# A change to a kernel

A Trainium2 kernel in Tile for eight cores. Each change is traced through the code before it is run; then its result is given, and at the end why.

## The inputs

From the reference program:

~~~python
D_MODEL = 2048
BATCH = 1
SEQ = 512
DEPTH = 1
CHUNK = 64
CONV_WIDTH = D_MODEL
CONV_K = 3
SSM_WIDTH = D_MODEL // 2
SSM_GROUP = 16
SSM_GROUPS = SSM_WIDTH // SSM_GROUP
SSM_STATE = 64
DT_MIN = 0.001
DT_MAX = 0.1
RMS_EPS = 1e-6
_SIZES = (CONV_WIDTH, CONV_WIDTH, CONV_WIDTH, CONV_WIDTH,
          SSM_WIDTH, SSM_WIDTH,
          D_MODEL, D_MODEL)
N_IN = int(sum(_SIZES))
SPLITS = tuple(int(s) for s in np.cumsum(_SIZES)[:-1])
kernel_name = "hybrid_conv_s5_gated_encoder"
_drawn_inputs = setup_float32
def setup_float32(seed: int = 0) -> dict:
    key = jax.random.key(0)
    ks = jax.random.split(key, 20)
    f32 = jnp.float32
    n = lambda k, shape, s: jax.random.normal(k, shape, f32) * s
    res_scale = 1.0 / math.sqrt(2.0 * DEPTH)
    G, P, c = SSM_GROUPS, SSM_STATE, SSM_GROUP
    a_im_base = math.pi * jnp.arange(P, dtype=f32)
    return {
        "x": n(ks[0], (BATCH, SEQ, D_MODEL), 1.0),
        "norm_g": 1.0 + n(ks[1], (DEPTH, D_MODEL), 0.02),
        "w_in": n(ks[2], (DEPTH, D_MODEL, N_IN), D_MODEL ** -0.5),
        "conv_w": n(ks[3], (DEPTH, CONV_K, CONV_WIDTH), CONV_K ** -0.5),
        "w_out_a": n(ks[4], (DEPTH, CONV_WIDTH, D_MODEL), CONV_WIDTH ** -0.5),
        "a_re": -0.5 + n(ks[5], (DEPTH, G, P), 0.01),
        "a_im": a_im_base + n(ks[6], (DEPTH, G, P), 0.01),
        "log_dt": jax.random.uniform(ks[7], (DEPTH, G), f32,
                                     math.log(DT_MIN), math.log(DT_MAX)),
        "b_re": n(ks[8], (DEPTH, G, P, c), (2.0 * c) ** -0.5),
        "b_im": n(ks[9], (DEPTH, G, P, c), (2.0 * c) ** -0.5),
        "c_re": n(ks[10], (DEPTH, G, c, P), (2.0 * P) ** -0.5),
        "c_im": n(ks[11], (DEPTH, G, c, P), (2.0 * P) ** -0.5),
        "d_skip": n(ks[12], (DEPTH, G, c), 1.0),
        "w_glu": n(ks[13], (DEPTH, SSM_WIDTH, SSM_WIDTH), SSM_WIDTH ** -0.5),
        "b_glu": n(ks[14], (DEPTH, SSM_WIDTH), 0.02),
        "w_out_b": n(ks[15], (DEPTH, SSM_WIDTH, D_MODEL), SSM_WIDTH ** -0.5),
        "w_o": n(ks[16], (DEPTH, D_MODEL, D_MODEL), D_MODEL ** -0.5 * res_scale),
        "final_g": 1.0 + n(ks[17], (D_MODEL,), 0.02),
    }
def setup_float32(seed=0):
    import zlib
    import numpy as np
    out = dict(_drawn_inputs(seed))
    spreads = {}
    factors = {'norm_g': 5.742,
     'a_re': 64.0,
     'a_im': 64.0,
     'log_dt': 64.0,
     'b_re': 64.0,
     'b_im': 64.0,
     'c_re': 64.0,
     'c_im': 64.0,
     'b_glu': 200.0,
     'final_g': 22.465,
     'd_skip': 4.719,
     'w_glu': 6.535,
     'w_out_b': 4.125}
    for name, (base, spread) in spreads.items():
        noise = np.random.default_rng([zlib.crc32(name.encode()), seed]).standard_normal(out[name].shape)
        drawn = base * np.exp(spread * noise) if base else spread * noise
        out[name] = __import__('jax').numpy.asarray(drawn.astype(out[name].dtype))
    for name, factor in factors.items():
        out[name] = (out[name] * factor).astype(out[name].dtype)
    return out
def setup_inputs():
    return {k: jnp.asarray(v).astype(jnp.bfloat16) for k, v in setup_float32(0).items()}
~~~

## The kernel

This version passes the check below.

~~~python
import math
import concourse.bass as bass
from concourse import mybir
from concourse.masks import make_identity
from concourse.replica_groups import CoreAddress, get_dma_mask_from_physical, logical_to_physical_core_id
BF = mybir.dt.bfloat16
F32 = mybir.dt.float32
U32 = mybir.dt.uint32
ALU = mybir.AluOpType
ACT = mybir.ActivationFunctionType
PSUM = bass.MemoryType.PSUM
ALL = ("core_a", "core_b", "hbm")
GROUPS = [list(range(8))]
MAGIC = 12602912.0
TWO_PI = 6.2831849
EPS = 1e-6
NL = 4
PARTS = (2, 4, 6)
AT = (0, 2, 6)
def input_shard_spec():
    return {
        "conv_w": (None, None, ALL),
        "w_out_a": (None, None, ALL),
        "a_re": (None, ALL, None),
        "a_im": (None, ALL, None),
        "log_dt": (None, ALL),
        "b_re": (None, ALL, None, None),
        "b_im": (None, ALL, None, None),
        "c_re": (None, ALL, None, None),
        "c_im": (None, ALL, None, None),
        "d_skip": (None, ALL, None),
        "w_glu": (None, None, ALL),
        "b_glu": (None, ALL),
        "w_out_b": (None, None, ALL),
        "w_o": (None, None, ALL),
        "final_g": (ALL,),
    }
def kernel(tc, ins, outs):
    nc = tc.nc
    V, S, P, T = nc.vector, nc.scalar, nc.gpsimd, nc.tensor
    with (
        tc.tile_pool(name="sb", bufs=1) as sb,
        tc.tile_pool(name="wk", bufs=2) as wk,
        tc.tile_pool(name="w8", bufs=5) as w8,
        tc.tile_pool(name="mm", bufs=5, space=PSUM) as mm,
        tc.tile_pool(name="aux", bufs=3, space=PSUM) as aux,
    ):
        ybAll = sb.tile([128, 8, 512], BF, name="ybAll")
        yb2All = sb.tile([128, 8, 512], BF, name="yb2All")
        yaAll = sb.tile([128, 2, 8, 512], BF, name="yaAll")
        MAx = sb.tile([128, 2, 8, 256], BF, name="MAx")
        MA = [ybAll[:].rearrange("p r n -> p (r n)")[:, t * 2048:(t + 1) * 2048].rearrange("p (r n) -> p r n", r=8) for t in range(2)]
        MA += [MAx[:, t] for t in range(2)]
        xT = sb.tile([128, NL, 512], BF, name="xT")
        Gx = sb.tile([128, 8, 262], BF, name="Gx")
        XGt = sb.tile([128, 6288], BF, name="XGt")
        XG = [XGt[:, a * 512:(a + n) * 512].rearrange("p (r k n) -> p r k n", r=8, n=64) for a, n in zip(AT, PARTS)]
        rbG = sb.tile([128, 8, 64], F32, name="rbG")
        g_ = lambda ap: ap.rearrange("p (r n) -> p r n", r=8)
        G = [g_(XGt[:, t * 2096:(t + 1) * 2096]) for t in range(3)] + [Gx[:]]
        shared = [XGt[:], rbG[:], ybAll[:], yb2All[:], yaAll[:], MAx[:], xT[:], Gx[:]]
        E = mybir.EngineType
        with (
            tc.collective(replica_groups=GROUPS, shared_outs=shared, sems=17) as cc,
            tc.manual_schedule(engines={E.PE, E.Activation, E.DVE, E.Pool, E.SP}),
        ):
            x = ins["x"][0]
            xv = x.rearrange("(j t) d -> j t d", t=4)
            w_in = ins["w_in"][0].rearrange("(k p) n -> p k n", p=128)
            rows = sb.tile([128, 128], BF, name="rows")
            ldt = sb.tile([36, 2], BF, name="ldt")
            xl = w8.tile([128, 4, 1024], BF, name="wseg")[:, :, 0:512]
            xw = w8.tile([128, 2, 2048], BF, name="wseg")[0:64, 0, :]
            wv = w8.tile([128, 16, 256], BF, name="wseg")
            wcg = w8.tile([128, 16, 256], BF, name="wseg")
            wuz = w8.tile([128, 16, 256], BF, name="wseg")
            wu, wz = wuz[:].rearrange("p (a k) n -> p a (k n)", a=2)[:, 0].rearrange("p (k n) -> p k n", n=128), \
                wuz[:].rearrange("p (a k) n -> p a (k n)", a=2)[:, 1].rearrange("p (k n) -> p k n", n=128)
            V.memset(rows[:], 0.0)
            S.dma_start(out=xl[:, :, 0:256], in_=xv[:, :, 0:256])
            S.dma_start(out=rows[0:16, :], in_=ins["norm_g"][0].rearrange("(k p) -> k p", p=128))
            pid = nc.sync.partition_id()
            nc.sync.dma_start(out=xw, in_=x[bass.ds(pid * 64, 64), :].rearrange("(j t) d -> t j d", t=4))
            def load_x(c):
                return nc.sync.dma_start(out=xl[:, :, c * 256:(c + 1) * 256], in_=xv[:, :, c * 256:(c + 1) * 256])
            def load_v(c):
                ks = slice(c * 4, (c + 1) * 4)
                return nc.sync.dma_start(out=wv[:, ks, :], in_=w_in[:, ks, bass.ds(pid * 256, 256)])
            def load_c(c):
                ks = slice(c * 4, (c + 1) * 4)
                return nc.sync.dma_start(out=wcg[:, ks, :], in_=w_in[:, ks, bass.ds(pid * 256 + 4096, 256)])
            def load_u(c):
                ks = slice(c * 4, (c + 1) * 4)
                return nc.sync.dma_start(out=wu[:, ks, :], in_=w_in[:, ks, bass.ds(pid * 128 + 8192, 128)])
            load_v(0)
            load_x(1)
            load_c(0)
            load_u(0)
            load_v(1)
            load_c(1)
            wrm = sb.tile([128, 512], BF, name="yb")
            V.memset(wrm[:], 0.0)
            pw_ = mm.tile([128, 512], F32, name="mt")
            for _ in range(6):
                T.matmul(pw_[:], lhsT=wrm[:, 0:128], rhs=wrm[:], start=True, stop=True)
            idf = sb.tile([128, 128], F32, name="idf")
            make_identity(nc, idf[:])
            idb = sb.tile([128, 128], BF, name="idb")
            V.tensor_copy(out=idb[:], in_=idf[:])
            P.dma_start(out=ldt[32:36, :], in_=ins["log_dt"][0].rearrange("(a b) -> a b", b=2))
            P.dma_start(out=rows[16:20, :], in_=ins["a_re"][0].rearrange("(a b) p -> a (b p)", b=2))
            P.dma_start(out=rows[20:24, :], in_=ins["a_im"][0].rearrange("(a b) p -> a (b p)", b=2))
            P.dma_start(out=rows[24:30, :], in_=ins["conv_w"][0].rearrange("k (i p) -> (k i) p", p=128))
            P.dma_start(out=rows[30:31, :], in_=ins["b_glu"][:, :])
            P.dma_start(out=rows[31:32, :], in_=ins["d_skip"].rearrange("o g c -> o (g c)"))
            Bn = sb.tile([128, 2, 4, 16], BF, name="Bn")
            Cn = sb.tile([128, 2, 2, 64], BF, name="Cn")
            def load_seg(off):
                t = w8.tile([128, 16, 256], BF, name="wseg")
                for ks in (slice(0, 8), slice(8, 16)):
                    nc.sync.dma_start(out=t[:, ks], in_=w_in[:, ks, bass.ds(pid * 256 + off, 256)])
                return t
            onesf = sb.tile([128, 128], F32, name="onesf")
            V.memset(onesf[:], 1.0)
            mh = sb.tile([128, 4], F32, name="mh")
            V.memset(mh[:], -0.5)
            epsc = sb.tile([128, 1], F32, name="epsc")
            V.memset(epsc[:], EPS)
            hpi = sb.tile([128, 1], F32, name="hpi")
            V.memset(hpi[:], TWO_PI / 4)
            sel = sb.tile([128, 128], F32, name="sel")
            for a in range(4):
                pr = slice(a * 32, (a + 1) * 32)
                V.tensor_copy(out=sel[pr, :].rearrange("p (b c) -> p b c", b=4),
                              in_=idf[pr, pr].unsqueeze(1).to_broadcast([32, 4, 32]))
            selb = sb.tile([128, 128], BF, name="selb")
            P.tensor_copy(out=selb[:], in_=sel[:])
            gm = sb.tile([128, 4], BF, name="gm")
            V.memset(gm[:], 0.0)
            for a in range(4):
                V.memset(gm[a * 32:(a + 1) * 32, a:a + 1], 1.0)
            png = aux.tile([128, 128], BF, name="ax")
            T.transpose(png[:, 0:16], rows[0:16, :], idb[0:16, 0:16])
            ng = sb.tile([128, 16], F32, name="ng")
            V.tensor_copy(out=ng[:], in_=png[:, 0:16])
            def xtr(k):
                pt = aux.tile([128, 512], BF, name="ax")
                for i in range(4):
                    T.transpose(pt[:, i * 128:(i + 1) * 128], xl[:, i, k * 128:(k + 1) * 128], idb[:])
                if k != 3:
                    V.tensor_scalar(out=xT[:, k, :], in0=pt[:], scalar1=ng[:, k:k + 1], scalar2=None, op0=ALU.mult)
                else:
                    S.activation(xT[:, k, :], pt[:], ACT.Copy, scale=ng[:, k:k + 1])
            ssq = sb.tile([64, 2], F32, name="ssq")
            rst = sb.tile([64, 1], F32, name="rst")
            rbo = sb.tile([128, 64], F32, name="rbo")
            rb = sb.tile([128, 512], F32, name="rb")
            rb2 = sb.tile([128, 512], F32, name="rb2")
            rbh = sb.tile([128, 512], BF, name="rbh")
            def s_ssq():
                for i in range(2):
                    jk = wk.tile([128, 2, 512], F32, name="jk")
                    S.activation(jk[0:64].rearrange("p a b -> p (a b)"), xw[:, i * 1024:(i + 1) * 1024], ACT.Square,
                                 accum_out=ssq[:, i:i + 1])
            def s_rstd():
                V.tensor_tensor(out=rst[:], in0=ssq[:, 0:1], in1=ssq[:, 1:2], op=ALU.add)
                V.tensor_scalar(out=rst[:], in0=rst[:], scalar1=1.0 / 2048.0, scalar2=EPS, op0=ALU.mult, op1=ALU.add)
                P.tensor_tensor(out=rst[:], in0=rst[:], in1=mh[0:64, 0:1], op=ALU.pow)
            dgs = sb.tile([128, 64], F32, name="dgs")
            P.memset(dgs[:], 0.0)
            def s_dg():
                V.tensor_scalar(out=dgs[0:64, :], in0=idf[0:64, 0:64], scalar1=rst[:], scalar2=None, op0=ALU.mult)
            def s_rbo():
                prb = aux.tile([128, 64], F32, name="ax")
                T.matmul(prb[:], lhsT=onesf[:], rhs=dgs[:], start=True, stop=True)
                V.tensor_copy(out=rbo[:], in_=prb[:])
                cc.remote_dma_broadcast_einops(rbG[:], rbo[:], remote_sem=cc.sems[10], repeat="R p f -> S p R f")
                cc.wait_inc(cc.sems[10], 16, acquire=[rbG[:]])
            xtr(0)
            xtr(1)
            s_ssq()
            pxo = aux.tile([128, 16 - NL, 64], BF, name="ax")
            for k in range(NL, 16):
                T.transpose(pxo[:, k - NL], xw[:, k * 128:(k + 1) * 128], idb[0:64, 0:64])
            xo_ = sb.tile([128, 16 - NL, 64], BF, name="xo_")
            def send_x(i):
                a, n = AT[i], PARTS[i]
                V.tensor_tensor(out=xo_[:, a:a + n], in0=pxo[:, a:a + n],
                                in1=ng[:, NL + a:NL + a + n].unsqueeze(2).to_broadcast([128, n, 64]), op=ALU.mult)
                cc.remote_dma_broadcast_einops(XG[i].rearrange("p r k n -> p r (k n)"), xo_[:, a:a + n].rearrange("p k n -> p (k n)"),
                                               remote_sem=cc.sems[XSEM[i]], repeat="R p f -> S p R f")
            XSEM = (8, 9, 15)
            send_x(0)
            send_x(1)
            sent = cc.last_trigger
            send_x(2)
            for i in range(3):
                cc.wait_inc(cc.sems[XSEM[i]], 16, acquire=[XG[i]])
            def behind_exchange():
                first = load_v(2)
                tc.add_manual_dep(first.ins, sent.ins.name,
                                  mybir.DependencyInfo(mybir.DependencyClass.Sync, mybir.DependencyReason.DATA), reason="exchange first")
                load_c(2)
                load_v(3)
                load_c(3)
                for c in (1, 2, 3):
                    load_u(c)
                wbg = load_seg(2048)
                nc.sync.dma_start(out=wz[:], in_=w_in[:, :, bass.ds(pid * 128 + 9216, 128)])
                wza = load_seg(6144)
                wglu = sb.tile([128, 8, 128], BF, name="wglu")
                nc.sync.dma_start(out=wglu[:], in_=ins["w_glu"][0].rearrange("(s p) e -> p s e", p=128))
                for r, nm in enumerate(("re", "im")):
                    P.dma_start(out=Cn[:, r, 0, :], in_=ins["c_" + nm][0].rearrange("g c p -> (g c) p"))
                for r, nm in enumerate(("re", "im")):
                    P.dma_start(out=Bn[:, r], in_=ins["b_" + nm][0].rearrange("(a b) p c -> (b p) a c", b=2))
                return wbg, wza, wglu
            jot = sb.tile([128, 128], F32, name="jot")
            P.iota(jot[:], pattern=[[1, 128]], base=0, channel_multiplier=0,
                   allow_small_or_imprecise_dtypes=True)
            Btz = sb.tile([128, 2, 4, 4, 2, 16], BF, name="Btz")
            P.memset(Btz[:], 0.0)
            CLb = sb.tile([128, 2, 4, 5, 2, 16], BF, name="CLb")
            P.memset(CLb[:], 0.0)
            D = sb.tile([128, 4, 4, 32], BF, name="D")
            P.memset(D[:], 0.0)
            SR = sb.tile([128, 4, 129], BF, name="SR")
            SI = sb.tile([128, 4, 129], BF, name="SI")
            P.memset(SR[:, :, 0:1], 0.0)
            P.memset(SI[:, :, 0:1], 0.0)
            def t4(name):
                return sb.tile([128, 4], F32, name=name)
            prm = sb.tile([128, 36], F32, name="prm")
            are, aim, ldc = prm[:, 16:20], prm[:, 20:24], prm[:, 32:36]
            cwc = lambda tap, i: prm[:, 24 + 2 * tap + i:25 + 2 * tap + i]
            dt, xr, th, nn, f1, f4 = (t4(n) for n in ("dt", "xr", "th", "nn", "f1", "f4"))
            den, fre, fim, tmp4, pr_ = (t4(n) for n in ("den", "fre", "fim", "tmp4", "pr_"))
            xt = sb.tile([128, 4, 5], F32, name="xt")
            ph5 = sb.tile([128, 4, 5], F32, name="ph5")
            sn5 = sb.tile([128, 4, 5], F32, name="sn5")
            cs5 = sb.tile([128, 4, 5], F32, name="cs5")
            sinj = sb.tile([128, 4, 128], F32, name="sinj")
            cosj = sb.tile([128, 4, 128], F32, name="cosj")
            D0 = sb.tile([128, 4, 128], F32, name="D0")
            bgl = sb.tile([128, 1], F32, name="bgl")
            Bb = sb.tile([128, 2, 4, 16], F32, name="Bb")
            BT = sb.tile([128, 2, 4, 128], BF, name="BT")
            Cz = sb.tile([128, 2, 4, 16], F32, name="Cz")
            dg32 = sb.tile([128, 4, 32], F32, name="dg32")
            fl = lambda t: t[:].rearrange("p a b -> p (a b)")
            def s_params():
                V.tensor_copy(out=rows[32:36, :].rearrange("a (b p) -> a b p", b=2),
                              in_=ldt[32:36, :].unsqueeze(2).to_broadcast([4, 2, 64]))
                ppr = aux.tile([128, 128], BF, name="ax")
                T.transpose(ppr[:], rows[:], idb[:])
                V.tensor_copy(out=prm[:, 16:36], in_=ppr[:, 16:36])
                V.tensor_scalar(out=bgl[:], in0=prm[:, 30:31], scalar1=0.5, scalar2=None, op0=ALU.mult)
                V.tensor_scalar(out=gm[:], in0=gm[:], scalar1=prm[:, 31:32], scalar2=None, op0=ALU.mult)
            def s_dskip():
                pd = aux.tile([128, 4], F32, name="ax")
                T.matmul(pd[:], lhsT=selb[:], rhs=gm[:], start=True, stop=True)
                V.tensor_tensor(out=dg32[:], in0=sel[:, 0:32].unsqueeze(1).to_broadcast([128, 4, 32]),
                                in1=pd[:].unsqueeze(2).to_broadcast([128, 4, 32]), op=ALU.mult)
            def s_den():
                V.tensor_tensor(out=den[:], in0=are, in1=are, op=ALU.mult)
                V.tensor_tensor(out=tmp4[:], in0=aim, in1=aim, op=ALU.mult)
                V.tensor_tensor(out=den[:], in0=den[:], in1=tmp4[:], op=ALU.add)
                V.reciprocal(out=den[:], in_=den[:])
            def turns(ph, n_):
                V.tensor_scalar(out=n_, in0=ph, scalar1=MAGIC, scalar2=None, op0=ALU.add)
                V.tensor_scalar(out=n_, in0=n_, scalar1=MAGIC, scalar2=None, op0=ALU.subtract)
                V.tensor_tensor(out=ph, in0=ph, in1=n_, op=ALU.subtract)
                V.scalar_tensor_tensor(out=n_, in0=ph, scalar=-1.0, in1=ph, op0=ALU.mult, op1=ALU.max)
            def s_exp():
                S.activation(dt[:], ldc, ACT.Exp)
            def s_phase():
                V.tensor_tensor(out=xr[:], in0=are, in1=dt[:], op=ALU.mult)
                V.tensor_tensor(out=xt[:], in0=xr[:].unsqueeze(2).to_broadcast([128, 4, 5]),
                                in1=jot[:, 0:5].unsqueeze(1).to_broadcast([128, 4, 5]), op=ALU.mult)
                V.tensor_tensor(out=th[:], in0=aim, in1=dt[:], op=ALU.mult)
                C1 = 6.28125
                C2 = 2.0 * math.pi - C1
                V.tensor_scalar(out=nn[:], in0=th[:], scalar1=1.0 / (2.0 * math.pi), scalar2=MAGIC, op0=ALU.mult, op1=ALU.add)
                V.tensor_scalar(out=nn[:], in0=nn[:], scalar1=MAGIC, scalar2=None, op0=ALU.subtract)
                V.scalar_tensor_tensor(out=f1[:], in0=nn[:], scalar=-C1, in1=th[:], op0=ALU.mult, op1=ALU.add)
                V.scalar_tensor_tensor(out=f1[:], in0=nn[:], scalar=-C2, in1=f1[:], op0=ALU.mult, op1=ALU.add)
                V.tensor_scalar(out=f1[:], in0=f1[:], scalar1=1.0 / (2.0 * math.pi), scalar2=None, op0=ALU.mult)
            a5 = sb.tile([128, 4, 5], F32, name="a5")
            def s_pow():
                S.activation(xt[:], xt[:], ACT.Exp)
                V.tensor_tensor(out=ph5[:], in0=f1[:].unsqueeze(2).to_broadcast([128, 4, 5]),
                                in1=jot[:, 0:5].unsqueeze(1).to_broadcast([128, 4, 5]), op=ALU.mult)
                turns(ph5[:], a5[:])
                V.tensor_scalar(out=nn[:], in0=f1[:], scalar1=4.0, scalar2=MAGIC, op0=ALU.mult, op1=ALU.add)
                V.tensor_scalar(out=nn[:], in0=nn[:], scalar1=MAGIC, scalar2=None, op0=ALU.subtract)
                V.scalar_tensor_tensor(out=f4[:], in0=f1[:], scalar=4.0, in1=nn[:], op0=ALU.mult, op1=ALU.subtract)
            def s_sin5():
                S.activation(sn5[:], ph5[:], ACT.Sin, scale=TWO_PI)
                S.activation(cs5[:], a5[:], ACT.Sin, scale=-TWO_PI, bias=hpi[:])
            phj = wk.tile([128, 4, 128], F32, name="f", bufs=7)
            aj = wk.tile([128, 4, 128], F32, name="f", bufs=7)
            def s_tab1():
                P.tensor_copy(out=D0[:], in_=xt[:, :, 4:5].to_broadcast([128, 4, 128]))
                P.memset(D0[:, :, 0:1], 0.0)
                V.tensor_tensor(out=phj[:], in0=f4[:].unsqueeze(2).to_broadcast([128, 4, 128]),
                                in1=jot[:].unsqueeze(1).to_broadcast([128, 4, 128]), op=ALU.mult)
                V.tensor_scalar(out=aj[:], in0=phj[:], scalar1=MAGIC, scalar2=None, op0=ALU.add)
            def s_tab2():
                V.tensor_scalar(out=aj[:], in0=aj[:], scalar1=MAGIC, scalar2=None, op0=ALU.subtract)
                V.tensor_tensor(out=phj[:], in0=phj[:], in1=aj[:], op=ALU.subtract)
                V.scalar_tensor_tensor(out=aj[:], in0=phj[:], scalar=-1.0, in1=phj[:], op0=ALU.mult, op1=ALU.max)
            def s_sinj():
                S.activation(sinj[:], phj[:], ACT.Sin, scale=TWO_PI)
                S.activation(cosj[:], aj[:], ACT.Sin, scale=-TWO_PI, bias=hpi[:])
                dmy = wk.tile([128, 1], F32, name="dmy")
                S.activation(dmy[:], hpi[:], ACT.Gelu_apprx_tanh)
            def s_ratio():
                V.tensor_tensor(out=cs5[:], in0=cs5[:], in1=xt[:], op=ALU.mult)
                V.tensor_tensor(out=sn5[:], in0=sn5[:], in1=xt[:], op=ALU.mult)
                pi_ = sn5[:, :, 1]
                V.tensor_scalar(out=pr_[:], in0=cs5[:, :, 1], scalar1=1.0, scalar2=None, op0=ALU.subtract)
                V.tensor_tensor(out=fre[:], in0=pr_[:], in1=are, op=ALU.mult)
                V.tensor_tensor(out=tmp4[:], in0=pi_, in1=aim, op=ALU.mult)
                V.tensor_tensor(out=fre[:], in0=fre[:], in1=tmp4[:], op=ALU.add)
                V.tensor_tensor(out=fre[:], in0=fre[:], in1=den[:], op=ALU.mult)
                V.tensor_tensor(out=fim[:], in0=pi_, in1=are, op=ALU.mult)
                V.tensor_tensor(out=tmp4[:], in0=pr_[:], in1=aim, op=ALU.mult)
                V.tensor_tensor(out=fim[:], in0=fim[:], in1=tmp4[:], op=ALU.subtract)
                V.tensor_tensor(out=fim[:], in0=fim[:], in1=den[:], op=ALU.mult)
            def cmul(eng, tag, shape, ar, ai, br, bi, outs_, conj=False):
                n = 1
                for d in shape[1:]:
                    n *= d
                dims = "abc"[:len(shape) - 1]
                pat = f"p ({' '.join(dims)}) -> p {' '.join(dims)}"
                kw = {d: s for d, s in zip(dims[:-1], shape[1:-1])}
                tv = []
                if eng is P:
                    t_ = [wk.tile([128, 320], F32, name=f"cm{q}", bufs=1)[:, 0:n] for q in range(2)]
                else:
                    tj = wk.tile([128, 2, 512], F32, name="jk")
                    t_ = [tj[:, q, 0:n] for q in range(2)]
                for q in range(2):
                    tv.append(t_[q].rearrange(pat, **kw))
                eng.tensor_tensor(out=tv[0], in0=ar, in1=br, op=ALU.mult)
                eng.tensor_tensor(out=tv[1], in0=ai, in1=bi, op=ALU.mult)
                for ps, o_re, _ in outs_:
                    eng.tensor_tensor(out=o_re, in0=tv[0][ps], in1=tv[1][ps], op=ALU.add if conj else ALU.subtract)
                eng.tensor_tensor(out=tv[0], in0=ar, in1=bi, op=ALU.mult)
                eng.tensor_tensor(out=tv[1], in0=ai, in1=br, op=ALU.mult)
                for ps, _, o_im in outs_:
                    eng.tensor_tensor(out=o_im, in0=tv[0][ps], in1=tv[1][ps], op=ALU.subtract if conj else ALU.add)
            HALF = [slice(0, 64), slice(64, 128)]
            def s_bb():
                bc16 = lambda ap: ap.unsqueeze(2).to_broadcast([128, 4, 16])
                cmul(V, "a", [128, 4, 16], bc16(fre[:]), bc16(fim[:]), Bn[:, 0], Bn[:, 1],
                     [(slice(0, 128), Bb[:, 0], Bb[:, 1])])
            def s_b():
                pw = lambda t: t[:, :, 0:4][:, :, ::-1].unsqueeze(3).to_broadcast([128, 4, 4, 16])
                bb = lambda r: Bb[:, r].unsqueeze(2).to_broadcast([128, 4, 4, 16])
                cmul(V, "b", [128, 4, 4, 16], pw(cs5), pw(sn5), bb(0), bb(1),
                     [(HALF[b], Btz[HALF[b], 0, :, :, b, :], Btz[HALF[b], 1, :, :, b, :]) for b in range(2)])
            def s_bt(r):
                pbt = aux.tile([128, 512], BF, name="ax")
                for gp in range(4):
                    T.transpose(pbt[:, gp * 128:(gp + 1) * 128],
                                Btz[:, r, gp].rearrange("p a b c -> p (a b c)"), idb[:])
                if r == 0:
                    S.copy(out=BT[:, r].rearrange("p a b -> p (a b)"), in_=pbt[:])
                else:
                    S.copy(out=BT[:, r].rearrange("p a b -> p (a b)"), in_=pbt[:])
            def s_cn():
                V.tensor_copy(out=Cn[:, :, 1, :], in_=Cn[:, :, 0, :])
            def s_ct():
                pct = aux.tile([128, 2, 128], BF, name="ax")
                for r in range(2):
                    T.transpose(pct[:, r], Cn[:, r].rearrange("p d c -> p (d c)"), idb[:])
                for r in range(2):
                    pcv = pct[:, r].rearrange("p (a b c) -> p a b c", a=4, b=2)
                    for b in range(2):
                        V.tensor_scalar(out=Cz[HALF[b], r], in0=pcv[HALF[b], :, b, :],
                                        scalar1=-1.0 if r else 1.0, scalar2=None, op0=ALU.mult)
            def s_c():
                pw = lambda t: t[:].unsqueeze(3).to_broadcast([128, 4, 5, 16])
                cc_ = lambda r: Cz[:, r].unsqueeze(2).to_broadcast([128, 4, 5, 16])
                cmul(P, "c", [128, 4, 5, 16], pw(cs5), pw(sn5), cc_(0), cc_(1),
                     [(HALF[b], CLb[HALF[b], 0, :, :, b, :], CLb[HALF[b], 1, :, :, b, :]) for b in range(2)], conj=True)
            def s_taps():
                pk = aux.tile([128, 4, 4, 32], F32, name="ax")
                for gp in range(4):
                    for r in range(2):
                        for s_ in range(4):
                            T.matmul(pk[s_ * 32:(s_ + 1) * 32, gp].rearrange("p t c -> p (t c)"),
                                     lhsT=Btz[:, r, gp, 3].rearrange("p b c -> p (b c)"),
                                     rhs=CLb[:, r, gp, 0:4].rearrange("p t b c -> p (t b c)"),
                                     start=r == 0, stop=r == 1, tile_position=(0, s_ * 32))
                return pk
            def s_toep(pk):
                V.tensor_tensor(out=pk[:, :, 0, :], in0=pk[:, :, 0, :], in1=dg32[:], op=ALU.add)
                for s_ in range(4):
                    pr = slice(s_ * 32, (s_ + 1) * 32)
                    if s_ < 2:
                        S.copy(out=D[pr, :, s_:4, :], in_=pk[pr, :, 0:4 - s_, :])
                    else:
                        V.tensor_copy(out=D[pr, :, s_:4, :], in_=pk[pr, :, 0:4 - s_, :])
            def s_rb():
                gv = rbG[:].rearrange("p r (t j) -> p t r j", t=4)
                v4 = lambda a: a.rearrange("p (t r j) -> p t r j", t=4, r=8)
                for t in range(4):
                    V.tensor_copy(out=v4(rb[:])[:, t], in_=gv[:, t])
                S.activation(rb2[:], rb[:], ACT.Square)
                S.activation(rbh[:], rb[:], ACT.Copy, scale=0.25)
            steps = {
                4: [s_params],
                5: [s_exp, s_den],
                6: [s_phase],
                7: [s_pow, s_cn],
                8: [s_sin5, s_tab1],
                9: [s_tab2, s_dskip, s_ct],
                10: [s_ratio, s_sinj],
                11: [s_c, s_bb],
                12: [s_b],
                13: [s_rb],
            }
            pu = mm.tile([128, 512], F32, name="mt")
            pv = [mm.tile([128, 512], F32, name="mt") for _ in range(2)]
            pcg = [mm.tile([128, 512], F32, name="mt") for _ in range(2)]
            def xk(k):
                if k < NL:
                    return xT[:, k, :].rearrange("p (t r j) -> p t r j", t=4, r=8)
                i = max(q for q in range(3) if AT[q] <= k - NL)
                kk = k - NL - AT[i]
                return XG[i][:, :, kk, :].rearrange("p r (t j) -> p t r j", t=4)
            o4 = lambda ap: ap.rearrange("p (t r j) -> p t r j", t=4, r=8)
            def u_tiles(ks):
                for k in ks:
                    T.matmul(o4(pu[:]), lhsT=wu[:, k, :], rhs=xk(k), start=k == 0, stop=k == 15)
            def first(k, ps, w):
                for i in range(2):
                    T.matmul(o4(ps[i][:]), lhsT=w[:, k, i * 128:(i + 1) * 128], rhs=xk(k), start=k == 0, stop=k == 15)
            first(0, pv, wv)
            first(1, pv, wv)
            xtr(2)
            xtr(3)
            s_rstd()
            s_dg()
            first(0, pcg, wcg)
            first(1, pcg, wcg)
            for k in range(2, 16):
                if k == 5:
                    s_rbo()
                if k == 3:
                    wbg, wza, wglu = behind_exchange()
                if k == 4:
                    u_tiles(range(4))
                if k == 12:
                    u_tiles(range(4, 8))
                first(k, pv, wv)
                first(k, pcg, wcg)
                for f in steps.get(k, ()):
                    f()
            u_tiles(range(8, 16))
            s_bt(0)
            s_bt(1)
            pk = s_taps()
            wga = load_seg(10240)
            wgb = load_seg(12288)
            wob = sb.tile([128, 8, 256], BF, name="wob")
            nc.sync.dma_start(out=wob[:], in_=ins["w_out_b"][0].rearrange("(s p) e -> p s e", p=128))
            woa = sb.tile([128, 16, 256], BF, name="woa")
            nc.sync.dma_start(out=woa[:], in_=ins["w_out_a"][0].rearrange("(s p) e -> p s e", p=128))
            xo = sb.tile([128, 4, 256], BF, name="xo")
            nc.sync.dma_start(out=xo[:], in_=xv[:, :, bass.ds(pid * 256, 256)])
            fg = sb.tile([128, 256], BF, name="fg")
            nc.sync.dma_start(out=fg[:], in_=ins["final_g"][:].partition_broadcast(128))
            def proj(w, i, wide=True, mid=()):
                ps = mm.tile([128, 512], F32, name="mt")
                for k in range(16):
                    for at, f in mid:
                        if at == k:
                            f()
                    T.matmul(o4(ps[:]), lhsT=w[:, k, i * 128:(i + 1) * 128] if wide else w[:, k, :],
                             rhs=xk(k), start=k == 0, stop=k == 15)
                return ps
            U = sb.tile([128, 4, 128], BF, name="U")
            ur = sb.tile([128, 512], BF, name="ur")
            V.tensor_tensor(out=ur[:], in0=pu[:], in1=rb[:], op=ALU.mult)
            for n in range(16):
                gp, t = divmod(n, 4)
                (P.tensor_copy if n % 3 == 2 else V.tensor_copy)(out=U[t * 32:(t + 1) * 32, gp, :],
                                                                  in_=ur[gp * 32:(gp + 1) * 32, t * 128:(t + 1) * 128])
            t1 = [wk.tile([128, 512], F32, name="f", bufs=7) for _ in range(2)]
            cvp = [wk.tile([128, 6, 128], BF, name="cvp") for i in range(2)]
            def evac(ps, mul, out=None):
                f = wk.tile([128, 512], F32, name="f", bufs=7) if out is None else out
                S.copy(out=f[:], in_=ps[:])
                if mul is not None:
                    P.tensor_tensor(out=f[:], in0=f[:], in1=mul[:], op=ALU.mult)
                return f
            def t1_(i):
                evac(pv[i], rb2, t1[i])
            def cvp_(i):
                V.tensor_tensor(out=cvp[i][:, 2:6, :].rearrange("p a b -> p (a b)"), in0=pcg[i][:], in1=t1[i][:], op=ALU.mult)
            s_toep(pk)
            t1_(0)
            pE = [aux.tile([128, 512], F32, name="ax") for _ in range(2)]
            def e_in():
                for r in range(2):
                    for gp in range(4):
                        T.matmul(pE[r][:, gp * 128:(gp + 1) * 128], lhsT=BT[:, r, gp, :], rhs=U[:, gp, :], start=True, stop=True)
            t1_(1)
            pbg = [evac(proj(wbg, 0, mid=[(5, e_in)]), rbh)]
            pbg.append(evac(proj(wbg, 1), rbh))
            ca, sa, d0 = fl(cosj), fl(sinj), fl(D0)
            g12 = wk.tile([128, 2, 512], F32, name="jk")
            g1, g2 = g12[:, 0, :], g12[:, 1, :]
            g3_ = wk.tile([128, 512], F32, name="f", bufs=7)
            g3 = g3_[:]
            h12 = wk.tile([128, 2, 512], F32, name="jk")
            h1, h2 = h12[:, 0, :], h12[:, 1, :]
            V.tensor_tensor(out=g1, in0=pE[0][:], in1=ca, op=ALU.mult)
            V.tensor_tensor(out=g3, in0=pE[1][:], in1=sa, op=ALU.mult)
            V.tensor_tensor(out=g1, in0=g1, in1=g3, op=ALU.add)
            V.tensor_tensor_scan(h1, d0, g1, 0.0, op0=ALU.mult, op1=ALU.add)
            V.tensor_tensor(out=g2, in0=pE[1][:], in1=ca, op=ALU.mult)
            V.tensor_tensor(out=g3, in0=pE[0][:], in1=sa, op=ALU.mult)
            V.tensor_tensor(out=g2, in0=g2, in1=g3, op=ALU.subtract)
            V.tensor_tensor_scan(h2, d0, g2, 0.0, op0=ALU.mult, op1=ALU.add)
            v3 = lambda t: t.rearrange("p (a b) -> p a b", a=4)
            V.tensor_tensor(out=g1, in0=h1, in1=ca, op=ALU.mult)
            V.tensor_tensor(out=g2, in0=h2, in1=sa, op=ALU.mult)
            V.tensor_tensor(out=SR[:, :, 1:129], in0=v3(g1), in1=v3(g2), op=ALU.subtract)
            V.tensor_tensor(out=g1, in0=h2, in1=ca, op=ALU.mult)
            V.tensor_tensor(out=g2, in0=h1, in1=sa, op=ALU.mult)
            V.tensor_tensor(out=SI[:, :, 1:129], in0=v3(g1), in1=v3(g2), op=ALU.add)
            pza = [evac(proj(wza, 0), rb)]
            pY = aux.tile([128, 512], F32, name="ax")
            def y_out():
                gr = [slice(gp * 32, (gp + 1) * 32) for gp in range(4)]
                for t in range(4):
                    for gp in range(4):
                        T.matmul(pY[gr[gp], t * 128:(t + 1) * 128], lhsT=D[:, gp, t, :], rhs=U[:, gp, :],
                                 start=t == 0, stop=False, tile_position=(0, gp * 32), skip_group_check=True)
                for r, st_ in enumerate((SR, SI)):
                    for t in range(4):
                        for gp in range(4):
                            T.matmul(pY[gr[gp], t * 128:(t + 1) * 128],
                                     lhsT=CLb[:, r, gp, t + 1].rearrange("p b c -> p (b c)"),
                                     rhs=st_[:, gp, 0:128], start=False, stop=r == 1 and t == 3,
                                     tile_position=(0, gp * 32), skip_group_check=True)
                S.activation(yb[:], pY[:], ACT.Gelu_apprx_tanh)
            yb = wrm
            zs = evac(proj(wz, 0, wide=False, mid=[(9, y_out)]), rb)
            cc.remote_dma_broadcast_einops(ybAll[:], yb[:], remote_sem=cc.sems[0], repeat="R p f -> S p R f")
            cc.wait_inc(cc.sems[0], 16, acquire=[ybAll[:]])
            def tanh_half(out, in_, bias=None):
                if bias is None:
                    S.activation(out, in_, ACT.Tanh, scale=0.5)
                else:
                    S.activation(out, in_, ACT.Tanh, scale=0.5, bias=bias)
            cvp_(0)
            cvp_(1)
            cb = pbg
            for i in range(2):
                V.memset(cvp[i][:, 0:2, 0:1], 0.0)
                V.tensor_copy(out=cvp[i][:, 0:2, 1:128], in_=cvp[i][:, 4:6, 0:127])
                tap = lambda b: cvp[i][:, b:b + 4, :].rearrange("p a b -> p (a b)")
                co = wk.tile([128, 512], BF, name="co")
                V.tensor_scalar(out=co[:], in0=tap(0), scalar1=cwc(0, i), scalar2=None, op0=ALU.mult)
                V.scalar_tensor_tensor(out=co[:], in0=tap(1), scalar=cwc(1, i), in1=co[:], op0=ALU.mult, op1=ALU.add)
                V.scalar_tensor_tensor(out=co[:], in0=tap(2), scalar=cwc(2, i), in1=co[:], op0=ALU.mult, op1=ALU.add)
                V.tensor_tensor(out=cb[i][:], in0=pbg[i][:], in1=co[:], op=ALU.mult)
            zt = sb.tile([128, 512], BF, name="zt")
            tanh_half(zt[:], zs[:])
            zq = sb.tile([128, 512], BF, name="zq")
            V.tensor_scalar(out=zs[:], in0=zs[:], scalar1=0.125, scalar2=None, op0=ALU.mult)
            V.scalar_tensor_tensor(out=zq[:], in0=zt[:], scalar=1.0, in1=zs[:], op0=ALU.add, op1=ALU.mult)
            def ya_tile(i):
                za = pza[i]
                zt_ = wk.tile([128, 512], BF, name="zt_")
                tanh_half(zt_[:], za[:])
                V.tensor_tensor(out=za[:], in0=za[:], in1=cb[i][:], op=ALU.mult)
                ya = wk.tile([128, 512], BF, name="ya")
                V.scalar_tensor_tensor(out=ya[:], in0=zt_[:], scalar=1.0, in1=za[:], op0=ALU.add, op1=ALU.mult)
                cc.remote_dma_broadcast_einops(yaAll[:, i], ya[:], remote_sem=cc.sems[2 + i], repeat="R p f -> S p R f")
                cc.wait_inc(cc.sems[2 + i], 16, acquire=[yaAll[:, i]])
            sg = {}
            def gate(w, i, nm, mid=()):
                ps = proj(w, i, mid=mid)
                gs = wk.tile([128, 512], F32, name="f", bufs=7)
                V.tensor_tensor(out=gs[:], in0=ps[:], in1=rb[:], op=ALU.mult)
                t_ = sb.tile([128, 512], BF, name=f"s{nm}{i}")
                tanh_half(t_[:], gs[:])
                sg[nm, i] = t_
            pza.append(evac(proj(wza, 1), rb))
            ya_tile(0)
            pgl = aux.tile([128, 512], F32, name="ax")
            def glu():
                for s in range(8):
                    T.matmul(pgl[:], lhsT=wglu[:, s, :], rhs=ybAll[:, s, :], start=s == 0, stop=s == 7)
                gt = sb.tile([128, 512], BF, name="gt")
                tanh_half(gt[:], pgl[:], bias=bgl[:])
                gq = sb.tile([128, 512], BF, name="gq")
                V.tensor_tensor(out=gq[:], in0=yb[:], in1=zq[:], op=ALU.mult)
                V.scalar_tensor_tensor(out=yb2[:], in0=gt[:], scalar=1.0, in1=gq[:], op0=ALU.add, op1=ALU.mult)
                cc.remote_dma_broadcast_einops(yb2All[:], yb2[:], remote_sem=cc.sems[1], repeat="R p f -> S p R f")
                cc.wait_inc(cc.sems[1], 16, acquire=[yb2All[:]])
                ya_tile(1)
            yb2 = sb.tile([128, 512], BF, name="yb2")
            gate(wga, 0, "ga", mid=[(10, glu)])
            gate(wga, 1, "ga")
            wo = w8.tile([128, 16, 256], BF, name="wseg")
            nc.sync.dma_start(out=wo[:], in_=ins["w_o"][0].rearrange("(k p) e -> p k e", p=128))
            gate(wgb, 0, "gb")
            gate(wgb, 1, "gb")
            dmy2 = wk.tile([128, 1], F32, name="dmy")
            S.activation(dmy2[:], epsc[:], ACT.Sqrt)
            def mix(t):
                ts = slice(t * 128, (t + 1) * 128)
                m = wk.tile([128, 2, 128], BF, name="m")
                for i in range(2):
                    es = slice(i * 128, (i + 1) * 128)
                    pyb = mm.tile([128, 512], F32, name="mt")
                    for s in range(8):
                        T.matmul(pyb[:, 0:128], lhsT=wob[:, s, es], rhs=yb2All[:, s, ts], start=s == 0, stop=s == 7)
                    pya = mm.tile([128, 512], F32, name="mt")
                    for ii in range(2):
                        for s in range(8):
                            T.matmul(pya[:, 0:128], lhsT=woa[:, s * 2 + ii, es], rhs=yaAll[:, ii, s, ts],
                                     start=ii == 0 and s == 0, stop=ii == 1 and s == 7)
                    mb = wk.tile([128, 128], F32, name="mb")
                    ma = wk.tile([128, 128], F32, name="ma")
                    V.scalar_tensor_tensor(out=mb[:], in0=sg["gb", i][:, ts], scalar=1.0, in1=pyb[:, 0:128],
                                           op0=ALU.add, op1=ALU.mult)
                    V.scalar_tensor_tensor(out=ma[:], in0=sg["ga", i][:, ts], scalar=1.0, in1=pya[:, 0:128],
                                           op0=ALU.add, op1=ALU.mult)
                    V.tensor_tensor(out=m[:, i], in0=ma[:], in1=mb[:], op=ALU.add)
                cc.remote_dma_broadcast_einops(MA[t], m[:].rearrange("p i n -> p (i n)"), remote_sem=cc.sems[4 + t],
                                               repeat="R p f -> S p R f")
                cc.wait_inc(cc.sems[4 + t], 16, acquire=[MA[t]])
            for t in range(4):
                mix(t)
            ov = outs[0][0].rearrange("(c t) d -> t c d", t=4)
            ot_ = [w8.tile([128, 2, 2048], BF, name="wseg") for _ in range(2)]
            GSEM = [11, 12, 13, 14]
            LAST = [(0, 128), (128, 192), (192, 256)]
            def w_o(t):
                last = t == 3
                cols = LAST if last else [(0, 256)]
                po = [mm.tile([128, 512], F32, name="mt") for _ in cols]
                for p_, (a, b) in zip(po, cols):
                    if last:
                        T.matmul(p_[:, 0:b - a], lhsT=idb[:], rhs=xo[:, t, a:b], start=True, stop=False)
                pairs = list(zip(po, cols))
                for k, (p_, (a, b)) in [(k, q) for g in ([pairs[:1], pairs[1:]] if last else [pairs]) for k in range(16) for q in g]:
                        T.matmul(p_[:, 0:b - a], lhsT=MA[t][:, k // 2, (k % 2) * 128:(k % 2 + 1) * 128], rhs=wo[:, k, a:b],
                                 start=not last and k == 0, stop=k == 15)
                return po
            res = {t: wk.tile([128, 512], F32, name="f", bufs=7) for t in range(3)}
            junk = wk.tile([128, 256], BF, name="jk3")
            sms = [sb.tile([128, 1], F32, name=f"sm{t}") for t in range(4)]
            def add(t, po):
                V.tensor_tensor(out=res[t][:, 0:256], in0=po[0][:, 0:256], in1=xo[:, t, :], op=ALU.add)
                V.memset(G[t][:, 0, 258:262], 0.0)
            def pieces(t, po):
                if t < 3:
                    return [(res[t][:, 0:256], 0, 256)]
                return [(p_[:, 0:b - a], a, b) for p_, (a, b) in zip(po, LAST)]
            def square(t, po, c):
                r, a, b = pieces(t, po)[c]
                S.activation(junk[:, a:b], r, ACT.Square, accum_out=G[t][:, 0, 256 + 2 * c:258 + 2 * c].bitcast(F32))
            def gain(t, po, c):
                r, a, b = pieces(t, po)[c]
                V.tensor_tensor(out=G[t][:, 0, a:b], in0=r, in1=fg[:, a:b], op=ALU.mult)
            def prepare(t, po):
                if t < 3:
                    add(t, po)
                    square(t, po, 0)
                    gain(t, po, 0)
                else:
                    for c, d in enumerate((0, 2, 1)):
                        square(t, po, c)
                        gain(t, po, d)
            def mean(t):
                V.tensor_reduce(out=sms[t][:], in_=G[t][:, :, 256:262].bitcast(F32), axis=mybir.AxisListType.XY, op=ALU.add)
                S.activation(sms[t][:], sms[t][:], ACT.Sqrt, scale=1.0 / 2048.0, bias=epsc[:])
            def scale(t):
                sm = sms[t]
                o = ot_[t // 2][:, t % 2]
                o3 = o.rearrange("p (r n) -> p r n", r=8)
                S.activation(o3[:, 6:8], G[t][:, 6:8, 0:256], ACT.Copy, scale=sm[:])
                for a, b in ((0, 2), (2, 6)):
                    V.tensor_scalar(out=o3[:, a:b], in0=G[t][:, a:b, 0:256], scalar1=sm[:], scalar2=None, op0=ALU.mult)
                nc.sync.dma_start(out=ov[t, :, 0:512], in_=o[:, 0:512])
                nc.sync.dma_start(out=ov[t, :, 512:2048], in_=o[:, 512:2048])
            inv = lambda t: V.reciprocal(out=sms[t][:], in_=sms[t][:])
            p0 = w_o(0)
            prepare(0, p0)
            p1, p2, p3 = (w_o(t) for t in (1, 2, 3))
            for arm in tc.SwitchCoreId([E.Pool, E.SP, E.DVE, E.Activation]):
                rank = arm.logical % 8
                at = lambda r: logical_to_physical_core_id(arm.logical - rank + r, arm.node_id_4)
                masks = [get_dma_mask_from_physical(at(r), at(0)) for r in range(8)]
                if rank:
                    to = CoreAddress.from_physical(at(0))
                    for t, po in enumerate((None, p1, p2, p3)):
                        if t:
                            prepare(t, po)
                        cc.remote_dma(G[t][:, rank, :].bitcast(U32), G[t][:, 0, :].bitcast(U32), remote_sem=cc.sems[GSEM[t]],
                                      pid=to.pnc, routing_id=to.rid, dma_engine_mask=masks[rank])
                else:
                    def arrive(t):
                        cc.wait_inc(cc.sems[GSEM[t]], sum(bin(m).count("1") for m in masks[1:]), acquire=[G[t]])
                        mean(t)
                    prepare(1, p1)
                    arrive(0)
                    inv(0)
                    scale(0)
                    arrive(1)
                    add(2, p2)
                    square(2, p2, 0)
                    inv(1)
                    gain(2, p2, 0)
                    scale(1)
                    square(3, p3, 0)
                    gain(3, p3, 0)
                    arrive(2)
                    gain(3, p3, 2)
                    square(3, p3, 1)
                    inv(2)
                    gain(3, p3, 1)
                    square(3, p3, 2)
                    scale(2)
                    arrive(3)
                    inv(3)
                    scale(3)
~~~

## The check

Each version is built for the chip and then run in the instruction-level simulator with its race detector on. The run must end, and the outputs must be finite and agree with the reference within bounds. A version can fail by a data race, a semaphore race, a deadlock, NaN or inf, wrong values, a read of memory that it has not written, or a refusal by the build. The simulator fills memory that was never written with NaN and refuses most reads of bytes that still belong to an earlier tile. Tile gives a tile its slot at its first write; tiles of one tag take their slots in the order in which the code first writes them, while other ready work may be reordered; a deadlock over slots is found when the kernel is built.

## Change 1, to the kernel above

~~~diff
--- before.py
+++ after.py
@@ -389,11 +389,10 @@
                 pk = aux.tile([128, 4, 4, 32], F32, name="ax")
                 for gp in range(4):
                     for r in range(2):
-                        for s_ in range(4):
-                            T.matmul(pk[s_ * 32:(s_ + 1) * 32, gp].rearrange("p t c -> p (t c)"),
-                                     lhsT=Btz[:, r, gp, 3].rearrange("p b c -> p (b c)"),
-                                     rhs=CLb[:, r, gp, 0:4].rearrange("p t b c -> p (t b c)"),
-                                     start=r == 0, stop=r == 1, tile_position=(0, s_ * 32))
+                        T.matmul(pk[:, gp].rearrange("p t c -> p (t c)"),
+                                 lhsT=Btz[:, r, gp, 3].rearrange("p b c -> p (b c)").unsqueeze(1).to_broadcast([128, 4, 32]),
+                                 rhs=CLb[:, r, gp, 0:4].rearrange("p t b c -> p (t b c)"),
+                                 start=r == 0, stop=r == 1)
                 return pk
             def s_toep(pk):
                 V.tensor_tensor(out=pk[:, :, 0, :], in0=pk[:, :, 0, :], in1=dg32[:], op=ALU.add)
~~~

### Trace

1. There is one hunk, in `s_taps`. The loop `for s_ in range(4)` is removed, along with its output `pk[s_ * 32:(s_ + 1) * 32, gp]` and `tile_position=(0, s_ * 32)`. One matmul per (gp, r) now writes `pk[:, gp]`. Its stationary operand is `Btz[:, r, gp, 3]` flattened to [128, 32], then `.unsqueeze(1).to_broadcast([128, 4, 32])`. `rhs`, the `start`/`stop` flags, the tag "ax", and the pools and semaphores keep their text.

2. Shapes. `Btz` is [128, 2, 4, 4, 2, 16]. `Btz[:, r, gp, 3]` is [128, 2, 16], contiguous, so it merges to [128, 32]. After the broadcast its free dims are [0, 4], [1, 32], which is 128 weight columns. `CLb[:, r, gp, 0:4]` is [128, 4, 2, 16], contiguous over 128 elements, giving a moving operand of [128, 128]. `pk[:, gp]` is [128, 4, 32], flattened to [128, 128] fp32. K = 128, M = 128 and N = 128 all lie within the array and within 512 columns.

3. Values. A matmul gives `lhsT.T @ rhs`. Output row m = 32·s + q takes weight column (s, q), which through the zero step is column q of the 32. For m = 0 that is q = 0. For m = 37 it is s = 1, q = 5. For m = 127 it is s = 3, q = 31. The old matmul s wrote row q of the same product to partition 32·s + q. Every element of `pk` therefore has the same sum over the same 128 partitions.

4. Does `start` in one gp spoil another gp? `pk` is 4·4·32·4 bytes = 2048 bytes, one bank holding all four gp. Trip gp = 0: r = 0 has start, clears the bits of the bank in all four quadrants and overwrites columns 0 to 127; r = 1 finds those bits set and adds. Trip gp = 1: start clears the bank's bits again, but not its data, so the finished gp = 0 sums remain. Trip gp = 3 ends the same way on columns 384 to 511. The Trainium skill's PSUM page says `first_mm` clears bits and not data, and each gp's two matmuls are adjacent, so no open group loses its bits.

5. Is the partition coverage different? Formerly four quadrants were started separately; now M = 128 spans partitions 0 to 127 in one instruction. No quadrant is partly written, so no stale rows are touched. With `tile_position` gone, the operands start at partition 0 and the output at partition 0, which is the full-array position. The row-tile hazard needs different row tiles, and here there is a single one.

6. Who writes the operands first? `P.memset(Btz[:], 0.0)` fills it and `s_b` at k = 12 writes both halves. `P.memset(CLb[:], 0.0)` and `s_c` at k = 11 fill `CLb`. The call `pk = s_taps()` comes after both and after `s_bt(1)`. The broadcast reads the same 32 elements per partition as before, so the tracked read range keeps the dependency on the `s_b` writes on DVE.

7. Consumers. `s_toep(pk)` adds `dg32` to `pk[:, :, 0, :]` and copies quadrants into `D`. All depend on TensorE writes that now cover the whole of `pk[:, gp]`; the count falls from 32 matmuls to 8. No wait is written by hand around this block, and the semaphores are Tile's. The neighbours on TensorE are the transposes of `s_bt(1)`, in another "ax" tile, and the first `proj`, into an "mt" tile. The slot order of "ax" is unchanged, since `pk` is still first written at the same place.

8. Is a stationary operand with a zero step legal? The SBUF page lets only dim 0 choose partitions, and dim 0 here is 128 rows at one row's step; later dims are element steps, so [0, 4], [1, 32] can be encoded. The source is bf16 in SBUF at an offset that is a multiple of 2 bytes. The kernel gives TensorE multi-dimensional moving operands in `xk(k)`, but no printed line gives a multi-dimensional `lhsT`. The TensorE page does describe a 3-D access pattern for DoubleRow weights, so more than one free dim is no novelty for the weight load. Fast weight load applies to 128 bf16 columns and bounds the column step to −1,023..1,024; the innermost step is 1. How it cuts a pattern whose outer dim has step 0 the Trainium skill does not say. Chunks of 32 columns coincide with the repeats, and no refusal follows from any printed rule.

9. Weighing. Values, bank bits, order and slots all agree with the earlier form. The riskiest new access is the broadcast `lhsT`: its free count of 128 matches the output's partitions in `pk[:, gp]`, and its bytes are written by `s_b` before `s_taps` runs. The residue is a build check on the shape of `lhsT`, for which no printed line gives grounds. Forecast: the version should pass.

Verdict before the run: it passes the check (chance of passing: 80 in 100).

### Result

The version was refused by the build.

~~~text
AssertionError: matmul: the stationary operand (lhsT) lowers to [[1024, 128], [0, 4], [1, 32]], which must be a [K, M] pattern with exactly one free dimension (got 3 dims including the partition dim); slice or rearrange lhsT so its free dims merge (the compiler back end: "RHS AP can only have one free dimension")
~~~

## Trying a fix

The build refuses the new lhsT because it lowers to [[1024, 128], [0, 4], [1, 32]]. A row of Btz has 2*4*4*2*16 = 1024 elements over 128 partitions; the added `.unsqueeze(1).to_broadcast([128, 4, 32])` supplies [0, 4], and the flattened (b c) run supplies [1, 32]. The steps 0 and 1 cannot merge, so there are two free dimensions where exactly one is allowed. The removed form used only the 32-column run. A repair that keeps one matmul per (gp, r) writing the whole of `pk[:, gp]` has to supply 128 weight columns at one constant step. Repeating the columns in SBUF by a DVE copy does that and keeps one matmul per (gp, r); restoring the four tile positions would undo the change. A tile of tag "jk" takes 2*4*128*2 = 2048 bytes inside a 4096-byte slot.

~~~diff
--- before.py
+++ after.py
@@ -387,9 +387,13 @@
                      [(HALF[b], CLb[HALF[b], 0, :, :, b, :], CLb[HALF[b], 1, :, :, b, :]) for b in range(2)], conj=True)
             def s_taps():
+                rep = wk.tile([128, 2, 4, 128], BF, name="jk")
+                for r in range(2):
+                    V.tensor_copy(out=rep[:, r].rearrange("p g (s c) -> p g s c", s=4),
+                                  in_=Btz[:, r, :, 3].rearrange("p g b c -> p g (b c)").unsqueeze(2).to_broadcast([128, 4, 4, 32]))
                 pk = aux.tile([128, 4, 4, 32], F32, name="ax")
                 for gp in range(4):
                     for r in range(2):
                         T.matmul(pk[:, gp].rearrange("p t c -> p (t c)"),
-                                 lhsT=Btz[:, r, gp, 3].rearrange("p b c -> p (b c)").unsqueeze(1).to_broadcast([128, 4, 32]),
+                                 lhsT=rep[:, r, gp],
                                  rhs=CLb[:, r, gp, 0:4].rearrange("p t b c -> p (t b c)"),
                                  start=r == 0, stop=r == 1)
~~~

Each `rep[:, r, gp]` is 128 adjacent bf16 elements, so the weights have one free dimension and the same values as before. The copy reads Btz after s_b on the same engine. The new risk is the rotation of tag "jk": h12 now waits for the s_taps matmuls, which precede e_in on TensorE, so no cycle arises. The tag grows by no bytes, and the copy has three free dimensions. A pass is strongly expected. Chance of passing: 92 in 100.

The patched version passed the check.

The run confirms that one merged run of 128 columns per (gp, r) builds and gives values within bounds; the patched version was not run on a chip. The patch cures the fault and keeps the eight matmuls. It gives up the direct reads of `Btz` by these matmuls: two DVE copies, queued after those of `s_rb`, now stand before the matmuls, and `h12` waits for those matmuls to free its "jk" slot.

## Why change 1 failed

The message itself supplies the rule: a stationary operand has to be a [K, M] pattern whose free dims merge into one. These two dims, of counts 4 and 32, would merge only if the outer step equalled the inner step times the inner count, which for this operand would be 1·32 = 32. The unchanged kernel met the rule by passing the bare 32-element run and leaving the repetition to the loop `for s_ in range(4)`, with one matmul for each output `pk[s_ * 32:(s_ + 1) * 32, gp]`.

On a chip. The build refuses this version, so no program exists and nothing reaches a chip.

The trace in hindsight. Step 8 went wrong. It formed the right pattern, "[0, 4], [1, 32]", noted that "no printed line gives a multi-dimensional `lhsT`", and then closed with "no refusal follows from any printed rule". That took the absence of a printed rule for leave to build. Its support, the 3-D pattern for DoubleRow weights, belongs to an explicit fp8 mode that this bf16 matmul does not set, so it says nothing for a plain load. Its remark that chunks of 32 coincide with the repeats did not bear on legality.

The printed code offered a hint: multi-dim slices used as `lhsT`, such as `CLb[:, r, gp, t + 1].rearrange("p b c -> p (b c)")`, are flattened to one run before use, while `rhs` from `xk(k)` keeps several dims. Step 8 should have left the legality open, and the forecast should have been lower.

Steps 3 and 4 hold: the patched version computes the product they describe, from columns repeated in SBUF. Step 9's "no printed line gives grounds" repeats step 8's error.

To carry over. When a change builds the stationary operand of a plain matmul (one without DoubleRow) by broadcasting or slicing, write out its step and count pairs and check that the free dims merge into one; a zero-step repeat in front of a run does not, even though a moving operand may have several dims.
